# A change to a kernel

A Trainium2 kernel in raw Bass. Each change is traced through the code before it is run; then its result is given, and at the end why.

## The inputs

From the reference program:

~~~python
D_MODEL = 1024
BATCH = 1
SEQ = 256
DEPTH = 2
D_MIX = D_MODEL
S5_WIDTH = D_MIX // 2
S5_GROUP_CH = 16
S5_GROUPS = S5_WIDTH // S5_GROUP_CH
S5_STATE = 64
S5_CHUNK = 128
GLA_WIDTH = D_MIX - S5_WIDTH
GLA_HEADS = 4
GLA_DK = GLA_WIDTH // 2
GLA_HEAD_K = GLA_DK // GLA_HEADS
GLA_HEAD_V = GLA_WIDTH // GLA_HEADS
GLA_GATE_RANK = 16
GLA_GATE_TAU = 16.0
GLA_CHUNK = 64
IN_SPLITS = (S5_WIDTH, S5_WIDTH + GLA_DK, S5_WIDTH + 2 * GLA_DK, S5_WIDTH + 2 * GLA_DK + GLA_WIDTH, S5_WIDTH + 2 * GLA_DK + 2 * GLA_WIDTH)
IN_COLS = S5_WIDTH + 2 * GLA_DK + 2 * GLA_WIDTH + GLA_GATE_RANK
D_FF = 7 * D_MODEL // 2
N_EXPERTS = 8
TOP_K = 2
N_DENSE = (DEPTH + 1) // 2
N_MOE = DEPTH // 2
DN_ALPHA = (2.0 * DEPTH) ** 0.25
DN_BETA = (8.0 * DEPTH) ** -0.25
N_MOD = 6
MOD_STD = 0.1
LN_EPS = 1e-5
RMS_EPS = 1e-6
CHUNK = 64
Q_BLOCK = 128
N_MEM = 256
EPS = 1e-6
DA_HEADS = 4
DA_DIM = 64
DA_VDIM = 2 * DA_DIM
SB_HEADS = 4
SB_DIM = 64
MLA_HEADS = 4
MLA_NOPE = 64
MLA_ROPE = 32
MLA_V = 64
def setup_inputs(seed=0):
    out = dict(first_inputs(seed))
    for name, value in second_inputs(seed + 1).items():
        if name != "x":
            out[name + "_2"] = value
    return out
def setup_inputs(seed=0):
    import zlib
    import numpy as np
    out = dict(_drawn_inputs(seed))
    spreads = {}
    factors = {'mod_b': 2.893,
     's5_lam_re': 64.0,
     's5_lam_im': 40.216,
     's5_log_dt': 4.942,
     's5_b_re': 25.698,
     's5_b_im': 45.076,
     's5_c_re': 8.0,
     's5_c_im': 20.488,
     's5_b_glu': 8.0,
     'gla_b_alpha': 8.0,
     'gla_head_gain': 4.893,
     'moe_b_router': 3.514,
     'mix_norm_g_2': 3.693,
     'da_q_norm_g_2': 8.0,
     'da_k_norm_g_2': 8.0,
     'da_lambda_2': 2.681,
     'da_subln_g_2': 8.0,
     'sb_out_g_2': 8.0,
     'mla_cq_norm_g_2': 8.0,
     'mla_ckv_norm_g_2': 6.389,
     'mla_q_norm_g_2': 8.0,
     'mla_k_norm_g_2': 8.0,
     'mla_out_g_2': 8.0,
     'memx_norm_g_2': 8.0,
     'mem_norm_g_2': 8.0,
     'mem_q_norm_g_2': 8.0,
     'mem_k_norm_g_2': 8.0,
     'ffn_norm_g_2': 3.627}
    for name, (base, spread) in spreads.items():
        noise = np.random.default_rng([zlib.crc32(name.encode()), seed]).standard_normal(out[name].shape)
        drawn = base * np.exp(spread * noise) if base else spread * noise
        out[name] = jnp.asarray(drawn.astype(out[name].dtype))
    for name, factor in factors.items():
        out[name] = (out[name] * factor).astype(out[name].dtype)
    return out
~~~

## The kernel

This version passes the check below. Parts that the changes do not touch are left out, as marked.

~~~python
import math
import numpy as np
import concourse.bass as bass
from concourse import mybir
from contextlib import ExitStack
F32 = mybir.dt.float32
F32R = mybir.dt.float32r
ALU = mybir.AluOpType
ACT = mybir.ActivationFunctionType
AX = mybir.AxisListType
ADD, SUB, MUL, MAX, MIN = ALU.add, ALU.subtract, ALU.mult, ALU.max, ALU.min
D, F, L = 1024, 3584, 2
# ... lines 13 to 17 left out
NCV, CV = 4, 1024
AR_N = 14848
# ... lines 20 to 80 left out
    def then_inc(self, signal, step=None):
        assert self.told is None, (signal.name, step)
        dry = self.eng.e is None
        self.told = (signal, signal.count(step, dry))
        if not dry:
            self.raw.then_inc(signal.sem, signal.by)
        return self
class Engine:
# ... lines 89 to 96 left out
    def wait_ge(self, signal, count, step=None):
        if self.e is not None:
            self.wait(signal, signal.value(count, step))
# ... lines 100 to 128 left out
    def tt(self, o, a, b, op):
        return self.did(lambda: self.e.tensor_tensor(o, a, b, op))
    def ts(self, o, a, s1, s2, op0, op1=None):
        if s2 is None:
            return self.did(lambda: self.e.tensor_scalar(o, a, s1, None, op0))
        return self.did(lambda: self.e.tensor_scalar(o, a, s1, s2, op0, op1))
    def stt(self, o, a, s, b, op0, op1):
        return self.did(lambda: self.e.scalar_tensor_tensor(out=o, in0=a, scalar=s, in1=b, op0=op0, op1=op1))
    def red(self, o, a, op):
        return self.did(lambda: self.e.tensor_reduce(out=o, in_=a, op=op, axis=AX.X))
    def cp(self, o, a):
        return self.did(lambda: self.e.tensor_copy(o, a))
    def rcp(self, o, a):
        return self.did(lambda: self.e.reciprocal(o, a))
# ... lines 143 to 146 left out
    def top8(self, o, a):
        return self.did(lambda: self.e.max(o, a))
    def act(self, o, a, f, bias=0.0, scale=1.0, acc=None):
        if acc is None:
            return self.did(lambda: self.e.activation(o, a, f, bias=bias, scale=scale))
        return self.did(lambda: self.e.activation(o, a, f, bias=bias, scale=scale, accum_out=acc))
# ... lines 153 to 164 left out
        self.dst, self.src, self.slot, self.use = dst, src, slot, use
        self.parts, self.raw, self.before = [], None, None
class Part:
    def __init__(self, i, load, src, hi, lo, kk, k0, last):
        self.i, self.load, self.src, self.hi, self.lo, self.kk, self.k0, self.last = i, load, src, hi, lo, kk, k0, last
        self.prev, self.both, self.los = None, None, 0
class Weights:
# ... lines 172 to 180 left out
        self.loads, self.parts, self.of, self.raws = [], [], {}, {}
    def plan(self, key, src, kt, n, raw=None, ring=NCV, both=False):
# ... lines 183 to 185 left out
        for g in range(0, kt, kg):
# ... lines 187 to 199 left out
            kk = min(kn, CV // n)
# ... lines 201 to 223 left out
    def fetch(self, sp, loads):
        for ld in loads:
            if ld.before is not None:
                if ld.before.raw is not None:
                    sp.wait_ge(*ld.before.raw)
                else:
                    sp.wait_ge(self.lo, ld.before.parts[-1].los)
# ... lines 231 to 240 left out
    def los(self, v, n):
        for p in self.parts[self.next_lo:self.next_lo + n]:
            if p.both is not None:
                v.wait_ge(self.hi, p.i + 2)
                v.tt(p.both[2], p.both[0], p.both[1].bitcast(F32), SUB).then_inc(self.lo)
            elif p.i == 0 or p.los != self.parts[p.i - 1].los:
                v.wait_ge(self.hi, p.i + 1)
                v.tt(p.lo, p.src, p.hi.bitcast(F32), SUB).then_inc(self.lo)
        self.next_lo += n
def run(strand, pieces=None):
    if pieces is None:
        for _ in strand:
            pass
    else:
        for _ in range(pieces):
            next(strand, None)
# ... lines 257 to 287 left out
def build(nc, w):
    ctx = ExitStack()
    with ctx:
# ... lines 291 to 297 left out
        X = sb("X", 2048)[:, :].rearrange("p (t n) -> p t n", t=2)
# ... lines 299 to 301 left out
        with nc.sbuf_tensor("HF", [128, 4096], F32) as HF:
            pass
        HTR = sbr("HTR", 4096).rearrange("p (z n) -> p z n", z=2)
        with nc.sbuf_tensor("WF", [128, 2 * NCV * CV], F32) as WF:
            pass
        WH, WL = sbr("WH", NCV * CV), sbr("WL", NCV * CV)
        with nc.sbuf_tensor("MOD", [128, 6144], F32) as MOD:
# ... lines 309 to 317 left out
        with nc.sbuf_tensor("AR", [128, AR_N], F32) as AR:
# ... lines 319 to 323 left out
        SMALL = sb("SMALL", 720)
        FLAG = ctx.enter_context(nc.sbuf_tensor("FLAG", [128, 1], mybir.dt.int32))[:, :]
        PS = ctx.enter_context(nc.psum_tensor("PS", [128, 8, 512], F32))
# ... lines 327 to 330 left out
        COL = SMALL[:, 0:8]
        def bk(b):
            return PS[:, b, :]
        def sm(a, n):
            return SMALL[:, a:a + n]
# ... lines 336 to 346 left out
        CW = SMALL[:, 256:272].rearrange("p (e t) -> p e t", t=2)
        RK = SMALL[:, 304:320].rearrange("p (e t) -> p e t", t=2)
        SEL = SMALL[:, 320:336].rearrange("p (t e) -> p t e", t=2)
# ... lines 350 to 358 left out
        W = Weights(signal, "", RG, PAIRS)
# ... lines 360 to 366 left out
        def plan_moe(P):
            todo = [(e, n) for e in range(NE) for n in range(7)]
            for j in range(len(todo) + 1):
                if j < len(todo):
                    e, n = todo[j]
                    cs = slice(n * 512, (n + 1) * 512)
# ... lines 373 to 547 left out
        def v_h_mod(v, r, l, isc):
# ... lines 549 to 555 left out
            def low(q):
                v.wait_ge(hm_a, r, f"h{q}")
                v.tt(HT8[1][:, 2 * q:2 * q + 2, :], H[:, q % 2, 0:512].rearrange("p (k n) -> p k n", k=2),
                     HT8[0][:, 2 * q:2 * q + 2, :].bitcast(F32), SUB).then_inc(hm_v, f"l{q}")
# ... lines 560 to 568 left out
        def pe_project(pe, key, cols, first, ready, between=lambda j: None):
            ready(2)
            for j in range((cols + 511) // 512):
# ... lines 572 to 574 left out
                for p in W.of[(*key, j)]:
# ... lines 576 to 580 left out
                    for t in range(2):
                        for k in range(p.kk):
                            kk = p.k0 + k
# ... lines 584 to 588 left out
        def a_project(a, key, cols, PR, ahead, between=lambda j: None, scale=1.0, ready=lambda: None):
            for j in range((cols + 511) // 512):
                nb = min(512, cols - j * 512)
                parts = W.of[(*key, j)]
# ... lines 593 to 596 left out
                a.wait_ge(W.used, parts[-1].i + 1)
# ... lines 598 to 600 left out
        def v_project(v, key, cols, PR, ahead, between=lambda j: None, scale=1.0):
            for j in range((cols + 511) // 512):
                nb = min(512, cols - j * 512)
                parts = W.of[(*key, j)]
# ... lines 605 to 608 left out
                v.wait_ge(W.used, parts[-1].i + 1)
# ... lines 610 to 631 left out
        KE = WF[:, 1536:3072].rearrange("p (l n) -> p l n", l=NLEV)
# ... lines 633 to 646 left out
        def pe_gla(pe, l):
# ... lines 648 to 678 left out
            for c in range(2):
                def scores(i):
# ... lines 681 to 684 left out
                    for lev in range(7):
                        o = PS[:, 1, lev * 128:(lev + 1) * 128] if lev < 4 else PS[:, 2, (lev - 4) * 128:(lev - 3) * 128]
                        kk = KE[p0:p0 + 64, lev, tok(t)] if lev < 6 else kT[p0:p0 + 64, c, tok(t)]
# ... lines 688 to 725 left out
        def v_gla(v, l):
# ... lines 727 to 754 left out
            v.tt(T3, B3[:, :, 63:64].broadcast_to([128, 8, 64]), B3, SUB).then_inc(gla_v, "kd")
# ... lines 756 to 775 left out
            for c in range(2):
                def level(lev):
# ... lines 778 to 781 left out
                    v.tt(T4[:, :, 1, :], B4[:, :, 1, :], ref, SUB).then_inc(gla_v, f"lev{c}{lev}")
# ... lines 783 to 801 left out
                for i in range(4):
# ... lines 803 to 812 left out
                    v.red(SR[:, i % 2], SMX.rearrange("p (l i) -> p i l", l=7), ADD).then_inc(gla_v, f"SR{c}{i}")
# ... lines 814 to 825 left out
        def a_gla(a, l):
# ... lines 827 to 836 left out
            a.act(tA, bT, ACT.Exp).then_inc(gla_a, "eb")
            yield
            a.wait_ge(gla_v, l, "kd")
            a.act(tA, tA, ACT.Exp).then_inc(gla_a, "ekd")
            a.act(sm(48, 8), bT.rearrange("p c (m s) -> p (c m) s", s=64)[:, :, 63], ACT.Exp).then_inc(gla_a, "ebl")
            for c in range(2):
                for lev in range(NLEV):
# ... lines 844 to 848 left out
                    a.act(tB[:, lev % 2], tA[:, lev % 2], ACT.Exp).then_inc(gla_a, f"e{c}{lev}")
# ... lines 850 to 971 left out
        def a_s5_rows(a):
            yield
            a.wait_ge(s5_lam_in, 3)
            a.act(LDT, LDT, ACT.Exp).then_inc(sw_a, "dt")
# ... lines 976 to 1097 left out
        def pe_s5(pe, l):
# ... lines 1099 to 1120 left out
            for q in range(4):
# ... lines 1122 to 1129 left out
                x.then_inc(s5_pe, f"P{q}")
            for q in range(4):
# ... lines 1132 to 1141 left out
                pe.wait_ge(s5_v if q % 2 else s5_a, l, f"P{q}")
# ... lines 1143 to 1147 left out
        def v_s5(v, l):
# ... lines 1149 to 1171 left out
            v.tt(G1, G1, G3, SUB).then_inc(s5_v, "Hr")
# ... lines 1173 to 1175 left out
            for q in (1, 3):
                yield
                v.wait_ge(s5_pe, l, f"P{q}")
                v.cp(PO[q // 2][:, 1].rearrange("p s j h -> p j s h"), PS[0:63, 4 + q, :].rearrange("p (j s h) -> p j s h", j=4, s=4)).then_inc(s5_v, f"P{q}")
# ... lines 1180 to 1191 left out
        def a_s5(a, l):
# ... lines 1193 to 1203 left out
            for q in (0, 2):
                yield
                a.wait_ge(s5_pe, l, f"P{q}")
                a.act(PO[q // 2][:, 0].rearrange("p s j h -> p j s h"),
                      PS[0:63, 4 + q, :].rearrange("p (j s h) -> p j s h", j=4, s=4), ACT.Copy).then_inc(s5_a, f"P{q}")
# ... lines 1209 to 1235 left out
        def nothing(*_):
# ... lines 1237 to 1272 left out
        def pe_glu(pe, l):
# ... lines 1274 to 1280 left out
            for p in W.of["glu", l]:
# ... lines 1282 to 1284 left out
                for o in range(4):
                    for k in range(p.kk):
                        kk = p.k0 + k
# ... lines 1288 to 1294 left out
            for h in range(2):
                for p in W.of["w_out", l, h]:
# ... lines 1297 to 1300 left out
                    for t in range(2):
                        for k in range(p.kk):
                            kk = p.k0 + k
# ... lines 1304 to 1306 left out
        def v_glu(v, l):
            yield
            v.wait_ge(glu_a, l, "y")
            v.stt(yT[1], Y2, 0.5, yT[0].bitcast(F32), MUL, SUB).then_inc(glu_v, "y")
            for i, k0 in enumerate((0, 2)):
                yield
                v.wait_ge(glu_a, l, f"g{k0}")
                v.tt(gE[1][:, k0:k0 + 2, :], pair(i), gE[0][:, k0:k0 + 2, :].bitcast(F32), SUB).then_inc(glu_v, f"g{k0}")
# ... lines 1315 to 1344 left out
        def pe_matmul_out(pe, key, src, kt):
            for h in range(2):
                for p in W.of[(*key, h)]:
                    pe.wait_ge(W.lo, p.los)
                    for t in range(2):
                        for k in range(p.kk):
                            kk = p.k0 + k
# ... lines 1352 to 1357 left out
        def v_post_ln(v, r, gt, parts, acc=None):
            for h in range(2):
                c = slice(h * 512, (h + 1) * 512)
                if acc is None:
                    yield
                    v.wait_ge(W.used, parts[h].i + 1)
# ... lines 1364 to 1386 left out
        def v_ln_rest(v, r, to):
            v.wait_ge(ln_in, 2 * r + 2)
            for t in range(2):
# ... lines 1390 to 1392 left out
                if t:
                    x.then_inc(ln_v, "rest")
# ... lines 1395 to 1412 left out
        def a_ln_rows(a, l, name, after):
            if after is not None:
                a.wait_ge(ln_v, after, "rest")
# ... lines 1416 to 1423 left out
        def pe_out(pe, l):
            def x():
                yield from pe_glu(pe, l)
                def ready():
                    if l == 0:
                        pe.wait_ge(sw_v, 1, "jobK3")
                    else:
                        pe.wait_ge(rt_v, 0, "bias")
# ... lines 1432 to 1464 left out
        SG = AR[:, 2048:3072].rearrange("p (t n) -> p t n", t=2)
        AC = AR[:, 3072:4096].rearrange("p (t n) -> p t n", t=2)
        AT = [ATR[:, z * 1024:(z + 1) * 1024].rearrange("p (k n) -> p k n", k=4) for z in range(2)]
        ffn_pe, ffn_v, ffn_a = signal("ffn_pe"), signal("ffn_v"), signal("ffn_a")
        def pe_up(pe, parts, b0, ready, mid=None):
            for j, p in enumerate(parts):
                if j == 2 and mid is not None:
                    mid()
                pe.wait_ge(W.lo, p.los)
                for t in range(2):
                    for k in range(p.kk):
                        kk = p.k0 + k
                        ready(kk)
                        x = pe.mm3(PS[:, b0 + 2 * t, :], HT8[0][:, kk, tok(t)], HT8[1][:, kk, tok(t)], p.h3[:, k, :],
                                   p.l3[:, k, :], kk == 0, kk == 7)
                x.then_inc(W.used)
        def pe_down(pe, parts, r, first, last):
            for p in parts:
                pe.wait_ge(W.lo, p.los)
                i = p.k0
                for t in range(2):
                    pe.wait_ge(ffn_v, r, f"lo{t}")
                    for h in range(2):
                        c = slice(h * 512, (h + 1) * 512)
                        x = pe.mm3(PS[:, t * 2 + h, :], AT[0][:, i, tok(t)], AT[1][:, i, tok(t)], p.h3[:, 0, c], p.l3[:, 0, c],
                                   first and i == 0, last and i == 3)
                x.then_inc(W.used)
        def pe_ffn(pe, gate, up, down, nblk, r0, ready, sums=None):
            for n in range(nblk):
# ... lines 1494 to 1497 left out
                beside = n == sums
                pe_up(pe, W.of[gate(n)], 4, ready,
                      (lambda: pe_sums(pe, lambda: pe.wait_ge(ffn_v, r - 1, "lo0"))) if beside else None)
                if beside:
# ... lines 1502 to 1505 left out
                if up is not None:
                    pe_up(pe, W.of[up(n)], 5, ready)
# ... lines 1508 to 1515 left out
        def v_ffn(v, up, down, nblk, r0, between=nothing, beside=nothing):
            for n in range(nblk):
# ... lines 1518 to 1520 left out
                beside(n)
                if up is not None:
                    W.los(v, 4)
                for t in range(2):
# ... lines 1525 to 1527 left out
                    if up is None:
                        v.tt(AC[:, t], SG[:, t], SG[:, t], MUL).then_inc(ffn_v, f"ac{t}")
                    else:
                        v.wait_ge(W.used, W.of[up(n)][-1].i + 1)
# ... lines 1532 to 1534 left out
                for t in range(2):
                    v.wait_ge(ffn_a, r, f"hi{t}")
                    v.tt(AT[1][:, :, tok(t)], PS[:, 5 + 2 * t, :].rearrange("p (k n) -> p k n", k=4),
                         AT[0][:, :, tok(t)].bitcast(F32), SUB).then_inc(ffn_v, f"lo{t}")
            W.los(v, 4)
        def a_ffn(a, gate, up, down, nblk, r0, scale=lambda t: 1.0, ready=lambda: None, beside=nothing):
            for n in range(nblk):
                r = r0 + n
                W.his(a, 4)
                beside(n)
                a.wait_ge(W.used, W.of[gate(n)][-1].i + 1)
                ready()
                for t in range(2):
                    if n:
                        a.wait_ge(ffn_v, r - 1, f"ac{t}")
                    a.act(SG[:, t], PS[:, 4 + 2 * t, :], ACT.Relu if up is None else ACT.Silu,
                          scale=scale(t)).then_inc(ffn_a, f"sg{t}")
                if up is not None:
# ... lines 1553 to 1561 left out
        RW = AR[:, 14720:14784].rearrange("p (k e) -> p k e", k=8)
        RWR = [ATR[:, z * 64:(z + 1) * 64].rearrange("p (k e) -> p k e", k=8) for z in range(2)]
        RB = AR[:, 14784:14792]
# ... lines 1565 to 1567 left out
        rt_pe, rt_v, rt_a = signal("router_pe"), signal("router_v"), signal("router_a")
        bias_out, tb_in = signal("bias_out", by=16), signal("bias_tiles_in", by=16)
        flag_v = signal("flag_v")
        def a_second_in(a):
# ... lines 1572 to 1580 left out
            a.dma(RB, rowb(w["moe_b_router"][0, :])).then_inc(rt_in)
# ... lines 1582 to 1586 left out
        def v_second_in(v):
# ... lines 1588 to 1593 left out
            v.cp(BIAS, PS[0:8, 5, 0:384]).then_inc(rt_v, "bias")
            yield
            v.wait_ge(rt_a, 0, "rw")
            v.tt(RWR[1], RW, RWR[0].bitcast(F32), SUB).then_inc(rt_v, "rw")
        def a_second_out(a):
            yield
            a.wait_ge(rt_in, 2)
            a.act(RWR[0], RW, ACT.Copy).then_inc(rt_a, "rw")
            yield
            a.wait_ge(rt_v, 0, "bias")
            a.dma(scratch, BIAS).then_inc(bias_out)
        def pe_router(pe):
            pe.wait_ge(rt_v, 0, "rw")
            for t in range(2):
                for k in range(8):
                    x = pe.mm3(PS[:, t, 0:8], HT8[0][:, k, tok(t)], HT8[1][:, k, tok(t)], RWR[0][:, k, :], RWR[1][:, k, :],
                               k == 0, k == 7)
                x.then_inc(rt_pe, f"logits{t}")
            pe.wait_ge(rt_v, 0, "chosen")
            pe.mm(PS[:, 2, 0:8], UP, SEL[:, 0, :], True, True)
            pe.mm(PS[:, 2, 8:16], ONE, SEL[:, 0, :], True, False)
# ... lines 1615 to 1658 stand in the diff
        EAT = [ATR[:, z * 1024:(z + 1) * 1024].rearrange("p (u k n) -> p u k n", u=2, k=4) for z in range(2)]
        HE = [HTR[:, z, :].rearrange("p (u k n) -> p u k n", u=2, k=8) for z in range(2)]
        PP = AR[:, 4096:4608].rearrange("p (u t n) -> p u t n", u=2, t=2)
        GM = AR[:, 4608:5632].rearrange("p (g k n) -> p g k n", g=2, k=4)
        PT = PTR.rearrange("p (u n) -> p u n", u=2)
        DE = [DER[:, z * 1024:(z + 1) * 1024] for z in range(2)]
        moe_pe, moe_v, moe_a = signal("moe_pe"), signal("moe_v"), signal("moe_a")
        over_pe, over_v, over_a = signal("over_moe_pe"), signal("over_moe_v"), signal("over_moe_a")
        def pe_moe(pe, P, s_pe, s_v, s_a):
            def gather(e):
                u = e % 2
                pe.wait_ge(s_v, e, "pp")
                for g in range(2):
                    if e:
                        pe.wait_ge(s_a, e - 1, f"gm{g}")
                        if e > 1:
                            pe.wait_ge(s_v, e - 2, f"acc1{g}")
                        if g == 0:
                            pe.wait_ge(s_a, e - 1, "pt")
                    for k in range(4):
                        for t in range(2):
                            x = pe.mm(PS[:, 2 + g, k * 128:(k + 1) * 128], X[:, t, (g * 4 + k) * 128:(g * 4 + k + 1) * 128],
                                      PP[:, u, t], t == 0, t == 1)
                    x.then_inc(s_pe, f"ga{g}")
            def put_back(e):
                u = e % 2
                pe.wait_ge(s_a, e, "gm0")
# ... lines 1686 to 1696 stand in the diff
            def scatter(e):
                u = e % 2
                pe.wait_ge(s_a, e, "pt")
                for t in range(2):
                    for h in range(2):
                        c = slice(h * 512, (h + 1) * 512)
                        pe.wait_ge(s_v, e, f"de{h}")
                        if t:
                            pe.wait_ge(s_v, e, f"acc0{h}")
                        elif e:
                            pe.wait_ge(s_v, e - 1, f"acc1{h}")
                        pe.mm(PS[:, 2 + h, :], PT[:, u, tok(t)], DE[0][:, c], True, False)
                        pe.mm(PS[:, 2 + h, :], PT[:, u, tok(t)], DE[1][:, c], False, True).then_inc(s_pe, f"sc{t}{h}")
            def down(j):
                e, n = todo[j]
                for p in P.of["moe_down", e, n]:
                    pe.wait_ge(P.lo, p.los)
                    pe.wait_ge(s_v, j, "at")
                    if n == 0 and e:
                        for h in range(2):
                            pe.wait_ge(s_v, e - 1, f"de{h}")
                    i = p.k0
                    for h in range(2):
                        c = slice(h * 512, (h + 1) * 512)
                        x = pe.mm3(PS[:, h, :], EAT[0][:, j % 2, i, :], EAT[1][:, j % 2, i, :], p.h3[:, 0, c], p.l3[:, 0, c],
                                   n == 0 and i == 0, n == 6 and i == 3)
                    x.then_inc(P.used)
            gather(0)
# ... lines 1725 to 1736 stand in the diff
                if n == 3 and e + 1 < NE:
                    gather(e + 1)
                if n == 4 and e + 1 < NE:
                    put_back(e + 1)
                if n == 1 and e:
                    scatter(e - 1)
                if j:
                    down(j - 1)
                pe.wait_ge(s_v, j, "ac")
                for i in range(4):
                    x = pe.tr(PS[:, 4 + 2 * u, i * 128:(i + 1) * 128], EAC[:, u, i * 128:(i + 1) * 128], IDN)
# ... lines 1748 to 1754 stand in the diff
                if e > 1:
                    v.wait_ge(s_pe, e - 2, "pb")
                for t in range(2):
                    x = v.ts(PP[:, u, t], slots, RK[:, e, t:t + 1], None, ALU.is_equal)
                x.then_inc(s_v, "pp")
            def gather(e):
                u = e % 2
                for g in range(2):
                    v.wait_ge(s_a, e, f"he{g}")
                    v.tt(HE[1][:, u, g * 4:g * 4 + 4, :], GM[:, g], HE[0][:, u, g * 4:g * 4 + 4, :].bitcast(F32),
                         SUB).then_inc(s_v, f"he{g}")
            def scatter(e):
                for t in range(2):
                    for h in range(2):
                        c = slice(h * 512, (h + 1) * 512)
                        v.wait_ge(s_pe, e, f"sc{t}{h}")
                        v.stt(ACC[:, t, c], PS[:, 2 + h, :], CW[:, e, t:t + 1], ACC[:, t, c], MUL, ADD).then_inc(
                            s_v, f"acc{t}{h}")
            def results(e):
                for h in range(2):
                    c = slice(h * 512, (h + 1) * 512)
# ... lines 1776 to 1781 stand in the diff
                P.los(v, 8 if j else 4)
                v.wait_ge(s_a, j, "sg")
                v.wait_ge(P.used, P.of["moe_up", e, n][-1].i + 1)
                if j >= 2:
                    v.wait_ge(s_pe, j - 2, "at")
                v.tt(EAC[:, u], ESG[:, u], PS[:, 5 + 2 * u, :], MUL).then_inc(s_v, "ac")
                if n == 1 and e:
                    scatter(e - 1)
                P.los(v, 4)
                beside(e, n)
                if n == 0 and e:
# ... lines 1793 to 1797 left out
                v.wait_ge(s_a, j, "at")
                v.tt(EAT[1][:, u], four(4 + 2 * u), EAT[0][:, u].bitcast(F32), SUB).then_inc(s_v, "at")
            results(NE - 1)
            scatter(NE - 1)
        def a_moe(a, P, s_pe, s_v, s_a, beside=nothing):
            def gather(e):
                u = e % 2
                for g in range(2):
                    a.wait_ge(s_pe, e, f"ga{g}")
                    if e:
                        a.wait_ge(s_v, e - 1, f"he{g}")
                    for k in range(4):
                        c = 48 + 32 + g * 4 + k
# ... lines 1811 to 1817 stand in the diff
            def put_back(e):
                a.wait_ge(s_pe, e, "pb")
                if e > 1:
                    a.wait_ge(s_pe, e - 2, "sc11")
                a.act(PT[:, e % 2], PS[:, 2, 0:256], ACT.Copy).then_inc(s_a, "pt")
            def results(e):
                a.wait_ge(P.used, P.of["moe_down", e, 6][-1].i + 1)
                if e:
                    a.wait_ge(s_pe, e - 1, "sc11")
                for h in range(2):
                    a.act(DE[0][:, h * 512:(h + 1) * 512], PS[:, h, :], ACT.Copy).then_inc(s_a, f"de{h}")
            gather(0)
            put_back(0)
            for j, (e, n) in enumerate(todo):
                u = j % 2
                P.his(a, 4)
                a.wait_ge(P.used, P.of["moe_gate", e, n][-1].i + 1)
                if j >= 2:
                    a.wait_ge(s_v, j - 2, "ac")
                a.act(ESG[:, u], PS[:, 4 + 2 * u, :], ACT.Silu).then_inc(s_a, "sg")
                if j:
                    P.his(a, 4)
# ... lines 1840 to 1843 left out
                P.his(a, 4)
                beside(e, n)
                if n == 0 and e:
                    results(e - 1)
                if j >= 2:
                    a.wait_ge(P.used, P.of[("moe_down", *todo[j - 2])][-1].i + 1)
                a.wait_ge(s_pe, j, "at")
                a.act(EAT[0][:, u], four(4 + 2 * u), ACT.Copy).then_inc(s_a, "at")
            results(NE - 1)
        moe_ends = [0]
        def overflow(eng, key, program):
# ... lines 1855 to 1871 left out
            if eng.e is None:
# ... lines 1873 to 1882 left out
        PR2 = two(AR[:, 0:5440])
        ET = AR[:, 5440:7488].rearrange("p (m n) -> p m n", m=8)
        AM = AR[:, 7488:8512].rearrange("p (m n) -> p m n", m=4)
        AT2 = AR[:, 8512:9536].rearrange("p (u n) -> p u n", u=4)
        SCR_ALL = two(AR[:, 12800:14848])
# ... lines 1888 to 1916 left out
        def v_norm(v, r, gain, banks=(4, 5, 6, 7)):
            for i, k0 in enumerate(range(0, 8, 2)):
                v.wait_ge(nt_a, r, f"nh{i}")
                for k in range(2):
                    x = v.stt(HT8[1][:, k0 + k, :], PS[:, banks[i], k * 256:(k + 1) * 256], gain[:, k0 + k:k0 + k + 1],
                              HT8[0][:, k0 + k, :].bitcast(F32), MUL, SUB)
# ... lines 1923 to 1955 left out
        def pe_attend(pe, r, s_pe, s_v, s_a, qf, kf, wdt_of, v_of, sb_, tb, ob, E, A_T):
            for t in range(2):
                wdt = wdt_of(t)
                for i, m in enumerate(ORDER):
                    if t and i % 2 == 0:
                        yield
                        pe.wait_ge(s_a, r, f"c{t - 1}3")
                        pe.wait_ge(s_v, r, f"c{t - 1}2")
                        pe.wait_ge(s_a, r, f"ex{t - 1}3")
                    x = pe.mm(PS[:, sb_[i // 2], (i % 2) * wdt:(i % 2 + 1) * wdt], qf(m, t), kf(m, wdt), True, True)
                    x.then_inc(s_pe, f"s{t}{i}")
                for i in range(4):
                    yield
                    pe.wait_ge(s_a, r, f"ex{t}3" if sb_ == tb else f"ex{t}{i}")
                    if i >= 2:
                        pe.wait_ge(s_a if i % 2 else s_v, r, f"c{t}{i - 2}")
                    elif t and sb_ != tb:
                        pe.wait_ge(s_a if i % 2 else s_v, r, f"c{t - 1}{i + 2}")
                    for k in range(wdt // 128):
                        x = pe.tr(PS[:, tb[i % 2], k * 128:(k + 1) * 128], E[:, i, k * 128:(k + 1) * 128], IDN)
                    x.then_inc(s_pe, f"tr{t}{i}")
                    if i == 0 and t:
                        yield
                        pe.wait_ge(s_v, r, "o0")
                    if i:
                        yield
                        pv(pe, r, s_pe, s_v, s_a, t, i - 1, wdt, v_of, ob, A_T)
                yield
                pv(pe, r, s_pe, s_v, s_a, t, 3, wdt, v_of, ob, A_T)
        def pv(pe, r, s_pe, s_v, s_a, t, i, wdt, v_of, ob, A_T):
            pe.wait_ge(s_a if i % 2 else s_v, r, f"c{t}{i}")
# ... lines 1987 to 1989 left out
            x.then_inc(s_pe, f"pv{t}{i}")
        def v_attend(v, r, s_pe, s_v, s_a, st, wdt_of, hcol, mask, sb_, tb, ob, A_T, scale=None):
            mx, su = sm(st, 4), sm(st + 16, 4)
            for t in range(2):
                wdt = wdt_of(t)
                for b in range(2):
                    vw = PS[:, sb_[b], 0:2 * wdt].rearrange("p (m n) -> p m n", m=2)
                    yield
                    v.wait_ge(s_pe, r, f"s{t}{2 * b + 1}")
                    if mask:
                        v.ms(PS[0:64, sb_[b], 0:2 * wdt].rearrange("p (m n) -> p m n", m=2)[:, :, wdt - 64:wdt], NEG)
                    v.red(mx[:, 2 * b:2 * b + 2], vw, MAX)
# ... lines 2002 to 2006 left out
                x.then_inc(s_v, f"mx{t}")
                yield
                v.wait_ge(s_a, r, f"ex{t}3")
                v.rcp(su, su)
                for i in (0, 2):
                    yield
                    v.wait_ge(s_pe, r, f"tr{t}{i}")
                    if t:
                        v.wait_ge(s_pe, r, f"pv0{i}")
                    v.cp(A_T[:, i, 0:wdt], PS[:, tb[0], 0:wdt]).then_inc(s_v, f"c{t}{i}")
                yield
                v.wait_ge(s_pe, r, f"pv{t}3")
# ... lines 2019 to 2021 left out
        def a_attend(a, r, s_pe, s_v, s_a, st, wdt_of, sb_, tb, E, A_T, scale=None):
            mx, su = sm(st, 4), sm(st + 16, 4)
            for t in range(2):
                wdt = wdt_of(t)
                yield
                a.wait_ge(s_v, r, f"mx{t}")
                if t:
                    a.wait_ge(s_pe, r, "tr03")
                    a.wait_ge(s_v, r, "o0")
                for i in range(4):
                    a.act(E[:, i, 0:wdt], PS[:, sb_[i // 2], (i % 2) * wdt:(i % 2 + 1) * wdt], ACT.Exp, bias=mx[:, i:i + 1],
                          scale=1.0 if scale is None else sm(scale + 4 * t + ORDER[i], 1),
                          acc=su[:, i:i + 1]).then_inc(s_a, f"ex{t}{i}")
                for i in (1, 3):
                    yield
                    a.wait_ge(s_pe, r, f"tr{t}{i}")
                    if t:
                        a.wait_ge(s_pe, r, f"pv0{i}")
                    a.act(A_T[:, i, 0:wdt], PS[:, tb[1], 0:wdt], ACT.Copy).then_inc(s_a, f"c{t}{i}")
# ... lines 2041 to 2045 left out
        DST, D_AT = 64, 0
        lam_init = [0.8 - 0.6 * math.exp(-0.3 * l) for l in range(L)]
        def pe_diff(pe, l):
# ... lines 2049 to 2057 left out
            for t in range(2):
                wdt = 128 * (t + 1)
                per = 2 if t else 4
                for z in range(2):
# ... lines 2062 to 2066 left out
                    elif z:
                        yield
                        pe.wait_ge(da_a, l, f"ex{t}0")
# ... lines 2070 to 2097 left out
        def v_diff(v, l):
# ... lines 2099 to 2103 left out
            v.red(LAM, lsc, ADD).then_inc(da_v, "lam")
# ... lines 2105 to 2123 left out
            for t in range(2):
                wdt = 128 * (t + 1)
                per = 2 if t else 4
                for z in range(2):
                    mx = sm(DST + 4 * z, 4)
# ... lines 2129 to 2134 left out
                    v.ts(mx, mx, -1.0, None, MUL).then_inc(da_v, f"mx{t}{z}")
                s1, s2, r1 = sm(DST + 16, 4), sm(DST + 20, 4), sm(DST + 24, 4)
                yield
                v.wait_ge(da_a, l, f"ex{t}1")
# ... lines 2139 to 2161 left out
        def a_diff(a, l):
# ... lines 2163 to 2167 left out
            a.act(LAM, LAM, ACT.Exp).then_inc(da_a, "lam")
# ... lines 2169 to 2176 left out
            for t in range(2):
                wdt = 128 * (t + 1)
                per = 2 if t else 4
                for z in range(2):
                    yield
                    a.wait_ge(da_v, l, f"mx{t}{z}")
# ... lines 2183 to 2188 left out
                    x.then_inc(da_a, f"ex{t}{z}")
# ... lines 2190 to 2280 left out
        Z, LG, CS, SAT = (WF[:, 1024 * i:1024 * i + 1024].rearrange("p (m n) -> p m n", m=4) for i in range(2, 6))
# ... lines 2282 to 2327 left out
        def v_stick(v, l):
# ... lines 2329 to 2337 left out
            for t in range(2):
                wdt = 128 * (t + 1)
                zz, lg, cs = Z[:, :, 0:wdt], LG[:, :, 0:wdt], CS[:, :, 0:wdt]
# ... lines 2341 to 2349 left out
                v.tt(cs, cs, zz, ADD).then_inc(sb_v, f"e{t}")
# ... lines 2351 to 2366 left out
        def a_stick(a, l):
            for t in range(2):
                wdt = 128 * (t + 1)
                lg = LG[:, :, 0:wdt]
# ... lines 2371 to 2381 left out
                a.act(lg, lg, ACT.Ln, bias=1.0).then_inc(sb_a, f"l{t}")
                yield
                a.wait_ge(sb_v, l, f"e{t}")
                a.act(CS[:, :, 0:wdt], CS[:, :, 0:wdt], ACT.Exp).then_inc(sb_a, f"e{t}")
# ... lines 2386 to 2497 left out
        def a_latent(a, l):
# ... lines 2499 to 2509 left out
            a.act(LSC, AR[:, 12608:14144], ACT.Square).then_inc(la_a, "sq")
# ... lines 2511 to 2523 left out
        def v_heads(v, r, nb, dst, banks):
            for i, k0 in enumerate(range(0, nb, 2)):
                v.wait_ge(cat_a, r, f"h{nb}{k0}")
                v.tt(dst[1][:, k0:k0 + 2, :], pair(banks[i]), dst[0][:, k0:k0 + 2, :].bitcast(F32), SUB).then_inc(cat_v, f"l{nb}{k0}")
# ... lines 2528 to 2531 left out
        def v_add(v, parts):
            for h in range(2):
                v.wait_ge(W.used, parts[h].i + 1)
# ... lines 2535 to 2545 left out
        def pe_memory(pe, l):
            for p in W.of["mem_q", l]:
                pe.wait_ge(W.lo, p.los)
                for t in range(2):
                    for k in range(p.kk):
                        kk = p.k0 + k
                        pe.wait_ge(nt_v, 3 * l + 1, f"nl{kk // 2}")
# ... lines 2553 to 2602 left out
        def v_beside(v, n, rest):
            if n in (1, 2):
                run(rest, 2)
# ... lines 2606 to 2617 left out
        def ffn1():
            return (lambda n: ("gate", n)), (lambda n: ("up", n)), (lambda n: ("down", n))
# ... lines 2620 to 2645 left out
        def v_w_in(v, l):
            yield from v_h_mod(v, 2 * l, l, 1)
            rest = v_ln_rest(v, 1, X) if l else None
            yield from v_project(v, ("w_in", l), INC1, PR1, AHEAD1, (lambda j: run(rest, 1)) if l else (lambda j: None))
# ... lines 2650 to 2680 left out
        def pe_program(pe):
            pe.wait_ge(consts_in, 1)
            weave(pe, "start", p=pe_first(pe), r=pe_s5_first(pe))
            for l in range(L):
                if l:
                    run(pe_w_in(pe, 1))
# ... lines 2687 to 2693 left out
                else:
                    pe_router(pe)
                    pe_moe(pe, W, moe_pe, moe_v, moe_a)
                    overflow(pe, "pe", lambda: pe_moe(pe, OW, over_pe, over_v, over_a))
            pe.fence(ends)
            for l in range(L):
                pe.fence(ends)
                pe_norm(pe, 3 * l, lambda i: pe.wait_ge(add_v, 3 * l - 1, f"x{i // 2}") if l else None)
                run(pe_project(pe, ("w_in2", l), INC2, FIRST[2 + l], lambda k: pe.wait_ge(nt_v, 3 * l, f"nl{k // 2}")))
# ... lines 2703 to 2714 left out
        def v_program(v):
            v.ms(COL[:, 0:1], math.pi / 2)
            v.ms(COL[:, 1:2], 1.0)
            v.wait_ge(c_in, 1)
            v.ts(sm(16, 8), CB[:, 0:8], -80.0, None, MAX, None).then_inc(silu_v, "clamped")
            v.wait_ge(silu_a, 1)
            v.ts(sm(16, 8), sm(16, 8), 1.0, None, ADD)
            v.rcp(sm(16, 8), sm(16, 8))
# ... lines 2723 to 2729 left out
            for l in range(L):
                if l:
                    run(v_w_in(v, 1))
                v.fence(ends)
                v_mixers(v, l)
                v.fence(ends)
                v_out(v, l)
                v.fence(ends)
                if l == 0:
                    v_sums_clear(v)
                    s5w, rest = v_s5_out(v, 1), v_ln_rest(v, 0, X)
                    v_ffn(v, *ffn1()[1:], 7, 0, lambda: run(s5w, 1), lambda n: v_beside(v, n, rest))
                    run(v_post_ln(v, 1, GTF, [W.of["down", 6][-1]] * 2))
# ... lines 2743 to 2749 stand in the diff
            v.fence(ends)
            for l in range(L):
                v.fence(ends)
                v_norm(v, 3 * l, gcol(0, l))
                run(v_project(v, ("w_in2", l), INC2, PR2, AHEAD2, scale=rstd(1)))
                v.fence(ends)
                weave(v, f"attention{l}", b=v_stick(v, l), c=v_latent(v, l), d=v_diff(v, l), k=v_keys(v, l))
                v.fence(ends)
                W.los(v, 4)
                v_heads(v, l, 8, HT8, (4, 5, 6, 7))
                W.los(v, 8)
                v_add(v, [W.of["w_out2", l, h][-1] for h in range(2)])
# ... lines 2762 to 2767 left out
        def a_program(a):
            a.dma(KC[:, :], w["consts"]).then_inc(consts_in)
            a.wait_ge(silu_v, 0, "clamped")
            a.act(sm(16, 8), sm(16, 8), ACT.Exp, scale=-1.0).then_inc(silu_a)
# ... lines 2772 to 2777 left out
            for l in range(L):
                if l:
                    run(a_w_in(a, 1))
# ... lines 2781 to 2785 left out
                if l == 0:
                    a_ffn(a, *ffn1(), 7, 0, beside=lambda n: a_beside(a, n))
                else:
                    a_router(a)
                    a_moe(a, W, moe_pe, moe_v, moe_a, lambda e, n: a_ln_rows(a, 1, "ffn", 2) if (e, n) == (4, 5) else None)
                    overflow(a, "a", lambda: (OW.his(a, 4), a_moe(a, OW, over_pe, over_v, over_a)))
                    W.his(a, 4)
                run(a_post_ln(a, 2 * l + 1))
# ... lines 2794 to 2796 left out
            for l in range(L):
# ... lines 2798 to 2800 left out
                run(a_project(a, ("w_in2", l), INC2, PR2, AHEAD2, scale=rstd(0), ready=lambda: a.wait_ge(nt_v, 3 * l, "rs")))
# ... lines 2802 to 2848 left out
        assert W.next_hi >= len(W.parts) and W.next_lo >= len(W.parts)
# ... lines 2850 to 2888 left out
~~~

## The check

Each version is built for the chip and then run in the instruction-level simulator with its race detector on. The run must end, and the outputs must be finite and agree with the reference within bounds. A version can fail by a data race, a semaphore race, a deadlock, NaN or inf, wrong values, a read of memory that it has not written, or a refusal by the build. The simulator fills memory that was never written with NaN and refuses most reads of bytes that still belong to an earlier tile.

## Change 1, to the kernel above

~~~diff
--- before.py
+++ after.py
@@ -1615,44 +1615,46 @@
             pe.mm(PS[:, 2, 8:16], UP, SEL[:, 1, :], False, True)
             pe.mm(PS[:, 2, 16:24], ONE, SEL[:, 0, :], True, False)
             pe.mm(PS[:, 2, 16:24], ONE, SEL[:, 1, :], False, True).then_inc(rt_pe, "ranks")
+        RT_EX = AR[:, 8576:8594].rearrange("p (t n) -> p t n", t=2)
         def v_router(v):
             one8 = COL[:, 1:2].broadcast_to([128, 8])
-            lg, mx, gt_, eq, cs, ex = (AR[:, 8528 + i * 8:8536 + i * 8] for i in range(6))
+            gt_, eq, cs = (AR[:, 8528 + i * 8:8536 + i * 8] for i in range(3))
+            lg, mx = ([AR[:, 8600 + 16 * i + 8 * t:8608 + 16 * i + 8 * t] for t in range(2)] for i in range(2))
             for t in range(2):
                 v.wait_ge(rt_pe, 0, f"logits{t}")
-                v.tt(lg, PS[:, t, 0:8], RB, ADD)
-                v.top8(mx, lg)
-                v.ts(gt_, lg, mx[:, 1:2], None, ALU.is_gt)
-                v.ts(eq, lg, mx[:, 1:2], None, ALU.is_equal)
+                v.tt(lg[t], PS[:, t, 0:8], RB, ADD)
+                v.top8(mx[t], lg[t])
+                v.ts(gt_, lg[t], mx[t][:, 1:2], None, ALU.is_gt)
+                v.ts(eq, lg[t], mx[t][:, 1:2], None, ALU.is_equal)
                 v.scan(cs, one8, eq)
                 v.red(sm(280, 1), gt_, ADD)
                 v.ts(cs, cs, sm(280, 1), 2.0, ADD, ALU.is_le)
                 v.tt(eq, eq, cs, MUL)
-                v.tt(gt_, gt_, eq, ADD)
-                v.ts(ex, lg, mx[:, 0:1], None, SUB)
-                v.tt(sm(281, 1), mx[:, 1:2], mx[:, 0:1], SUB).then_inc(rt_v, f"less{t}")
-                v.wait_ge(rt_a, 0, f"exp{t}")
-                v.ts(sm(281, 1), sm(281, 1), 1.0, None, ADD)
-                v.rcp(sm(281, 1), sm(281, 1))
-                x = v.tt(SEL[:, t, :], gt_, one8, MUL)
-                if t:
-                    x.then_inc(rt_v, "chosen")
-                v.tt(gt_, gt_, ex, MUL)
-                v.ts(CW[:, :, t], gt_, sm(281, 1), None, MUL)
+                x = v.tt(SEL[:, t, :], gt_, eq, ADD)
+            x.then_inc(rt_v, "chosen")
+            for t in range(2):
+                v.ts(RT_EX[:, t, 0:8], lg[t], mx[t][:, 0:1], None, SUB)
+                x = v.tt(RT_EX[:, t, 8:9], mx[t][:, 1:2], mx[t][:, 0:1], SUB)
+            x.then_inc(rt_v, "less")
             v.wait_ge(rt_pe, 0, "ranks")
+            v.red(sm(282, 1), PS[:, 2, 16:24], MAX)
             for t in range(2):
                 v.ts(RK[:, :, t], PS[:, 2, t * 8:t * 8 + 8], 1.0, None, ADD)
                 v.tt(RK[:, :, t], RK[:, :, t], SEL[:, t, :], MUL)
                 v.ts(RK[:, :, t], RK[:, :, t], -1.0, None, ADD)
-            v.red(sm(282, 1), PS[:, 2, 16:24], MAX)
+        def v_shares(v):
             v.ts(FLAG, sm(282, 1), 128.0, None, ALU.is_gt).then_inc(flag_v)
             v.ms(ACC, 0.0)
+            v.wait_ge(rt_a, 0, "exp")
+            for t in range(2):
+                v.ts(sm(280, 1), RT_EX[:, t, 8:9], 1.0, None, ADD)
+                v.rcp(sm(280, 1), sm(280, 1))
+                v.tt(RT_EX[:, t, 0:8], RT_EX[:, t, 0:8], SEL[:, t, :], MUL)
+                v.ts(CW[:, :, t], RT_EX[:, t, 0:8], sm(280, 1), None, MUL)
         def a_router(a):
-            ex = AR[:, 8568:8576]
-            for t in range(2):
-                a.wait_ge(rt_v, 0, f"less{t}")
-                a.act(ex, ex, ACT.Exp)
-                a.act(sm(281, 1), sm(281, 1), ACT.Exp).then_inc(rt_a, f"exp{t}")
+            a.act(AR[:, 8595:8596], COL[:, 1:2], ACT.Exp)
+            a.wait_ge(rt_v, 0, "less")
+            a.act(RT_EX, RT_EX, ACT.Exp).then_inc(rt_a, "exp")
         todo = [(e, n) for e in range(NE) for n in range(7)]
         ESG = AR[:, 2048:3072].rearrange("p (u n) -> p u n", u=2)
         EAC = AR[:, 3072:4096].rearrange("p (u n) -> p u n", u=2)
@@ -1686,11 +1688,13 @@
                 for t in range(2):
                     x = pe.tr(PS[:, 2, tok(t)], PP[:, u, t], IDN)
                 x.then_inc(s_pe, "pb")
-            def up(parts, b, u):
+            def up(parts, b, u, begun=None):
                 for p in parts:
                     pe.wait_ge(P.lo, p.los)
                     for k in range(p.kk):
                         kk = p.k0 + k
+                        if begun is not None and kk % 4 == 0:
+                            pe.wait_ge(s_v, begun, f"he{kk // 4}")
                         x = pe.mm3(PS[:, b, :], HE[0][:, u, kk, :], HE[1][:, u, kk, :], p.h3[:, k, :], p.l3[:, k, :], kk == 0,
                                    kk == 7)
                     x.then_inc(P.used)
@@ -1725,12 +1729,9 @@
             put_back(0)
             for j, (e, n) in enumerate(todo):
                 u = j % 2
-                if n == 0:
-                    for g in range(2):
-                        pe.wait_ge(s_v, e, f"he{g}")
                 if j >= 2:
                     pe.wait_ge(s_v, j - 2, "at")
-                up(P.of["moe_gate", e, n], 4 + 2 * u, e % 2)
+                up(P.of["moe_gate", e, n], 4 + 2 * u, e % 2, e if n == 0 else None)
                 if j >= 2:
                     pe.wait_ge(s_v, j - 2, "ac")
                 up(P.of["moe_up", e, n], 5 + 2 * u, e % 2)
@@ -1748,7 +1749,7 @@
                 x.then_inc(s_pe, "at")
             down(len(todo) - 1)
             scatter(NE - 1)
-        def v_moe(v, P, s_pe, s_v, s_a, part, beside=nothing):
+        def v_moe(v, P, s_pe, s_v, s_a, part, beside=nothing, first=nothing):
             slots = KC[:, K_IOTA + 128 * part:K_IOTA + 128 * part + 128]
             def choose(e):
                 u = e % 2
@@ -1776,6 +1777,7 @@
                     v.wait_ge(s_a, e, f"de{h}")
                     v.tt(DE[1][:, c], PS[:, h, :], DE[0][:, c].bitcast(F32), SUB).then_inc(s_v, f"de{h}")
             choose(0)
+            first()
             gather(0)
             for j, (e, n) in enumerate(todo):
                 u = j % 2
@@ -1811,7 +1813,6 @@
                         x = a.act(GM[:, g, k, :], PS[:, 2 + g, k * 128:(k + 1) * 128], ACT.Identity, scale=MC[:, c:c + 1],
                                   bias=MC[:, c - 8:c - 7])
                     x.then_inc(s_a, f"gm{g}")
-                for g in range(2):
                     if e >= 2:
                         a.wait_ge(P.used, P.of["moe_up", e - 2, 6][-1].i + 1)
                     a.act(HE[0][:, u, g * 4:g * 4 + 4, :], GM[:, g], ACT.Copy).then_inc(s_a, f"he{g}")
@@ -2743,7 +2744,8 @@
                 else:
                     v_router(v)
                     rest = v_ln_rest(v, 2, H)
-                    v_moe(v, W, moe_pe, moe_v, moe_a, 0, lambda e, n: run(rest, 1) if n == 5 else None)
+                    v_moe(v, W, moe_pe, moe_v, moe_a, 0, lambda e, n: run(rest, 1) if n == 5 else None,
+                          lambda: v_shares(v))
                     overflow(v, "v", lambda: (OW.los(v, 4), v_moe(v, OW, over_pe, over_v, over_a, 1)))
                     W.los(v, 4)
                     run(v_post_ln(v, 3, GTF, None, ACC))
~~~

### Trace

1. Hunks in order.
 - Router: `gt_, eq, cs` move to AR 8528:8552. `lg[t]` move to 8600:8608 and 8608:8616, `mx[t]` to 8616:8624 and 8624:8632. New `RT_EX` is AR 8576:8594, seen as [128, 2, 9]. SEL is written directly. `less0/less1` and `exp0/exp1` become `less` and `exp`. The max into `sm(282, 1)` moves ahead of RK. FLAG, the ACC clear and CW move to `v_shares`.
 - `a_router`: a throwaway Exp writes AR 8595, then one Exp covers RT_EX.
 - `up` takes `begun` and waits `he0`/`he1` inside; the block of waits at `n == 0` goes.
 - `v_moe` takes `first`, called between `choose(0)` and `gather(0)`.
 - `a_moe.gather`: two g loops become one, giving order gm0, he0, gm1, he1.
 - The call passes `lambda: v_shares(v)` to the first v_moe only.

2. Do the new small buffers overlap each other? RT_EX ends at 8594, the throwaway is 8595, lg begins at 8600, mx ends at 8632. They are disjoint, also from 8528:8552. Printed MoE views of AR are ESG 2048:3072, EAC 3072:4096, PP 4096:4608, GM 4608:5632, RW 14720:14784 and RB 14784:14792, all clear. Where ACC, PTR and DER lie is left out. The old code touched only 8528:8576, so 8576:8632 is new ground that the printed lines cannot fully clear.

3. Arithmetic. Before: gt_ + eq went to SEL through a multiply by one; now `v.tt(SEL[:, t, :], gt_, eq, ADD)`, the same value. RT_EX[t, 0:8] = lg − mx0 and RT_EX[t, 8] = mx1 − mx0. After Exp, both are at most 1. Then 1 + exp(mx1−mx0), reciprocal, product with SEL, product with the reciprocal: the old CW. lg and mx must survive from the first loop into the second; each has its own t copy, so trip t=1 does not overwrite t=0. gt_, eq, cs and sm(280) are consumed within a trip. Values hold.

4. Signals of the router. `x` after the first loop is the t=1 SEL write, immediately given "chosen"; PE waits on it and reads both SEL halves. The t=0 write sits earlier on the same Vector queue, which the Trainium skill's PSUM page describes as strict FIFO for Vector. "less" hangs on the last RT_EX write, t=1 column 8. ACT waits `rt_v, 0, "less"`, rewrites RT_EX, gives "exp"; Vector waits for that before reading RT_EX. No Vector instruction touches RT_EX between "less" and that wait. Old names `less{t}`, `exp{t}` have no remaining printed waiter.

5. Could Vector and ACT lock? Vector: less, ranks, RK, pp, then waits exp. ACT: throwaway, waits less, exp, then a_moe. PE: logits, chosen, ranks, then waits pp. Ranks needs only chosen, and exp needs only less, both before any wait that closes a loop. No cycle.

6. PSUM bank 2. Vector reads ranks by `v.red(sm(282, 1), PS[:, 2, 16:24], MAX)` and two RK reads, all before `choose(0)` gives pp. PE's first overwrite is gather(0) after `pe.wait_ge(s_v, e, "pp")`. v_shares reads no PSUM, so bank 2 has no late reader. Logits banks 0 and 1 are read before chosen; `down` writes them much later.

7. Is anything needed before v_shares provides it? RK is ready for choose(0). CW is first read in Vector's scatter(0), at j=8 (e=1, n=1), after `first()` on the same queue. ACC is cleared there too, before that accumulation. FLAG comes from sm(282), written in v_router; neither choose nor RK writes it. Overflow is called later in all programs, and flag_v is given once. The overflow v_moe uses the default `nothing`, defined with `*_`, so ACC and CW are not reset.

8. Does the delayed ACC clear now run beside PE gather(0) and ACT? Those use X, PP, banks 2–3, GM, MC and HE. ACC must live with all of these throughout the experts, so sharing bytes with them would already spoil the sums. One short-lived neighbour is RT_EX: if ACC covered 8576:8594, the clear would race with the Exp. ACC's definition is left out; this stays open and is not guessed.

9. The throwaway Exp reads COL[:, 1:2] = 1.0, set at program start, and gives e, finite. It waits for nothing from rt_v. Earlier AR users are separated by `fence(ends)` in the Vector program; ACT's counterpart around it is left out. Nothing printed in the router writes 8595. Operands are SBUF fp32 and legal; the three-dimensional [128, 2, 9] pattern is legal for ACTIVATE.

10. PE `up`. kk = min(kn, 1024 // 512) makes parts of at most two k blocks. For e=0, begun=0 is not None. kk=0 waits he0, kk=4 waits he1; k 0–3 read HE half g=0, k 4–7 half g=1, exactly what each signal covers. Middle trip e=3: begun=3, same. Last e=7: same. At n>0 begun is None, but PE already passed he1 in that expert's first gate. The moe_up products follow in program order. Every removed wait therefore has a successor before its first reader.

11. Does waiting `P.lo` before he1 create a cycle? Vector's gather(e) waits only for ACT's he; ACT's he needs ga, which PE issued earlier (gather(e+1) at n==3 of expert e). For e=0, Vector finishes gather(0) before its first `P.los(v, 4)`. Both requirements were needed before as well, and `used` now comes no later. No cycle.

12. ACT gather. g=0: wait ga0, for e>0 wait Vector he0 of e−1 (GM[0] free), four GM writes, gm0, for e≥2 wait moe_up(e−2, 6), HE[0] half 0, he0. g=1 likewise. At e=0, HE half 0 may be written while PE still forms ga1, but gather reads X and PP, not HE. HTR has 2048 columns per z, the size HT8 would take; the router's HT8 reads precede ga0 on PE, whose matmuls complete in order. At e=2, both halves of slot 0 are guarded by the expert 0 wait.

13. Does a waiter rely on the old order gm0, gm1, he0, he1? PE gather waits `gm{g}` by name, put_back waits gm0 only, Vector waits `he{g}`. Counts come from named steps collected in the dry pass, so renumbering follows. Later PE gather overwriting bank 3 still waits gm1 of e−1. Vector he0 may now run while ACT writes GM[1] and HE half 1: different bytes, SBUF only.

14. ACT neighbours: the HE copy of half g now directly follows the GM writes it reads; earlier, half 0 had the gm1 group between, and half 1 had one copy. The Trainium skill's VectorE page warns that a same-engine read after write needs a semaphore. The same question applies to the v_shares chain rcp, tt, ts. Whether `did` inserts such a wait is in left-out lines. The printed router chains `tt`, `top8`, `ts` with a fresh scalar at each step, which only makes sense if the wrapper orders them; that is an inference, not a proof.

15. Weighing: every moved wait still precedes its reader, values are unchanged and no cycle appears. The riskiest new access is ACT and Vector use of AR 8576:8632, ordered by "less" and "exp" but resting on the hidden layout around ACC. Second is the back-to-back GM read, resting on `did`. No certain fault was met, so the forecast is that the version passes.

Verdict before the run: it passes the check (chance of passing: 84 in 100).

### Result

The version passed the check. It also gave the right result on a Trainium2 chip.

## Why change 1 passed

A near version failed with a data race:

~~~text
PsumBankConflict: PSUM bank conflict (core 0): PE WRITE(PS) and the earlier DVE READ(PS) both use PSUM bank 2, partitions 0-31, and nothing orders them: the earlier instruction is DVE instruction #873 and engine PE is only synchronized with DVE instructions through #872.
Prior Instruction I-19230 : DVE TensorReduce wait:S[moe_v]>=1 out=[dt.float32@SMALL_set+282:[[720, 128], [1, 1]]] in=[dt.float32@PS_set+1040:[[4096, 128], [1, 8]]] op=AluOpType.max axis=AxisListType.X  update:S[own_v]++1
[cut]
~~~

From that version to this one:

~~~diff
--- before.py
+++ after.py
@@ -1638,4 +1638,5 @@
             x.then_inc(rt_v, "less")
             v.wait_ge(rt_pe, 0, "ranks")
+            v.red(sm(282, 1), PS[:, 2, 16:24], MAX)
             for t in range(2):
                 v.ts(RK[:, :, t], PS[:, 2, t * 8:t * 8 + 8], 1.0, None, ADD)
@@ -1643,5 +1644,4 @@
                 v.ts(RK[:, :, t], RK[:, :, t], -1.0, None, ADD)
         def v_shares(v):
-            v.red(sm(282, 1), PS[:, 2, 16:24], MAX)
             v.ts(FLAG, sm(282, 1), 128.0, None, ALU.is_gt).then_inc(flag_v)
             v.ms(ACC, 0.0)
~~~

The easiest place to break was PSUM bank 2. PE's `gather(0)` writes it for `g == 0`, and the only wait on Vector in `gather(0)` before that write is `pe.wait_ge(s_v, e, "pp")`. The last `v.ts(PP[...])` of `choose(0)` gives `pp`, and `first()` runs `v_shares` after it. The passing version does `v.red(sm(282, 1), PS[:, 2, 16:24], MAX)` in `v_router`, before the RK reads and `choose(0)`. All Vector reads of the ranks thus precede `pp`, and `v_shares` touches only SBUF.

The near version had the `v.red` at the top of `v_shares`. Its message names that `TensorReduce`: `PS_set+1040` is 2 × 512 + 16, bank 2 column 16, and the output is `SMALL_set+282`. It is DVE #873, while PE is synchronized only through #872, which is likely the increment of `pp`. The other side is a PE write to bank 2, likely `gather(0)`.

The deciding rule is on the Trainium skill's PSUM page: two engines on one bank and quadrant must be ordered by semaphore, whatever the columns. The message applies the same rule. The code's `pp` supplies the order only for reads issued before it.

The split waits also hold: `up` waits `he0` at `kk` 0 and `he1` at `kk` 4, before each half's first read.

The trace in hindsight. The forecast was right. Step 6 decided it: it placed the max and both RK reads before `pp` and noted that `v_shares` reads no PSUM. Step 10 closed the moved `he` waits.

On step 4, the PSUM page calls the Vector queue strict FIFO, as does the TensorE page. Step 15 ranked AR 8576:8632 as the riskiest access, yet the neighbouring failure was at bank 2, which step 6 had already closed.

Steps 2, 8 and 9 rested on left-out layout and fences, and step 14 guessed at `did`. The pass settles these for the simulator, and the right result on the chip agrees. The message's `S[own_v]++1` on an instruction without a printed `then_inc` supports the guess that the wrapper adds its own signal.

To carry over. When work is moved behind a signal that lets PE reuse a PSUM bank, check that every Vector read of that bank, at any columns, is still issued before the signalling instruction.
